# A change to a kernel

A Trainium2 kernel in Tile. Each change is traced through the code before it is run; then its result is given, and at the end why.

## The inputs

From the reference program:

~~~python
D_MODEL = 1024
BATCH = 1
SEQ = 1024
DEPTH = 2
GLA_HEADS = 4
GLA_DK = 64
GLA_DV = 128
GLA_GATE_RANK = 16
GLA_TAU = 16.0
GLA_CHUNK = 64
MLA_HEADS = 4
MLA_NOPE = 128
MLA_ROPE = 64
MLA_V = 128
MLA_Q_RANK = 256
MLA_KV_RANK = 128
ROPE_THETA = 10000.0
ATTN_BLOCK = 128
D_GLA = GLA_HEADS * GLA_DV
D_MLA = MLA_HEADS * MLA_V
D_MIX = D_GLA + D_MLA
D_FF = 4 * D_MODEL
N_MOD = 6
RMS_EPS = 1e-6
IN_SIZES = (GLA_HEADS * GLA_DK, GLA_HEADS * GLA_DK, D_GLA, D_GLA, GLA_GATE_RANK,
            MLA_Q_RANK, MLA_KV_RANK, MLA_ROPE)
D_IN = sum(IN_SIZES)
DEPTH_2 = 1
CHUNK = 64
EPS = 1e-6
D_MIX_2 = D_MODEL
HEAD_DIM = 64
A_WIDTH = 3 * D_MIX_2 // 8
A_HEADS = A_WIDTH // HEAD_DIM
A_BLOCK = 128
B_WIDTH = 3 * D_MIX_2 // 8
B_HEADS = B_WIDTH // HEAD_DIM
CONV_WIDTH = 4
LRU_C = 8.0
C_WIDTH = D_MIX_2 - A_WIDTH - B_WIDTH
C_GROUP_DIM = 16
C_GROUPS = C_WIDTH // C_GROUP_DIM
C_STATE = 64
OFF_A_U = 0
OFF_A_V = OFF_A_U + A_WIDTH
OFF_B_X = OFF_A_V + A_WIDTH
N_GROUPS = 4
TOP_K = 2
def setup_inputs(seed=0):
    out = dict(first_inputs(seed))
    for name, value in second_inputs(seed + 1).items():
        if name != "x":
            out[name + "_2"] = value
    return out
def setup_inputs(seed=0):
    import zlib
    import numpy as np
    out = dict(_drawn_inputs(seed))
    spreads = {}
    factors = {'gla_out_norm': 5.075,
     'q_a_norm': 8.0,
     'kv_a_norm': 7.131,
     'q_norm_nope': 8.0,
     'k_norm_nope': 8.0,
     'q_norm_rope': 8.0,
     'k_norm_rope': 8.0,
     'norm_mix_g_2': 4.18,
     'a_v_norm_g_2': 8.0,
     'a_spatial_b_2': 8.0,
     'b_conv_b_2': 4.822,
     'b_rg_b_2': 8.0,
     'b_ig_b_2': 8.0,
     'c_a_re_2': 8.0,
     'c_glu_b_2': 8.0,
     'mix_out_norm_g_2': 5.119,
     'norm_ffn_g_2': 4.619,
     'router_group_b_2': 7.712,
     'router_expert_b_2': 23.343,
     'final_norm_g_2': 8.302}
    for name, (base, spread) in spreads.items():
        noise = np.random.default_rng([zlib.crc32(name.encode()), seed]).standard_normal(out[name].shape)
        drawn = base * np.exp(spread * noise) if base else spread * noise
        out[name] = jnp.asarray(drawn.astype(out[name].dtype))
    for name, factor in factors.items():
        out[name] = (out[name] * factor).astype(out[name].dtype)
    return out
~~~

## The kernel

This version passes the check below. Parts that the changes do not touch are left out, as marked.

~~~python
import numpy as np
from contextlib import ExitStack
import concourse.bass as bass
import concourse.tile as tile
from concourse import mybir
F32 = mybir.dt.float32
F32R = mybir.dt.float32r
I32 = mybir.dt.int32
AF = mybir.ActivationFunctionType
OP = mybir.AluOpType
AX = mybir.AxisListType
PSUM = bass.MemoryType.PSUM
DRAM = bass.MemoryType.DRAM
D = 1024
S = 1024
HALF = 512
EPS = 1e-6
NT = 8
# ... lines 19 to 25 left out
GLA_LEVELS = (64, 32, 16, 8, 4, 2, 1)
def host_constants():
    p = np.arange(128)
    c = {}
    c["k_ident"] = np.eye(128, dtype=np.float32)
    lv = []
    for m in GLA_LEVELS:
# ... lines 33 to 48 stand in the diff
class Base:
    def __init__(self, nc, tc, ctx, I):
        self.nc, self.tc, self.ctx, self.I = nc, tc, ctx, I
        e = ctx.enter_context
        self.cp = e(tc.tile_pool(name="cp", bufs=1))
        self.sb = e(tc.tile_pool(name="sb", bufs=1))
        self.pp = e(tc.tile_pool(name="pp", bufs=1, space=PSUM))
        self.dr = e(tc.tile_pool(name="dr", bufs=1, space=DRAM))
        self.cnt = {"X": 8, "Y": 8, "Z": 8, "M": 8, "e": 1, "t2": 4, "tg": 7, "a2": 4, "rl": 3, "bt": 4, "wr": 2, "wh": 2, "wl": 2}
        self.pcnt = {"ps": 4, "pS": 3, "pO": 1}
        self.R = ("X", "Y", "Z", "M")
# ... lines 60 to 64 left out
    def pg(self, tag, shape=(128, 1024), dt=F32):
        return self.sb.tile(list(shape), dt, tag=tag, name=self.nm(tag), bufs=self.cnt[tag])
    def t2(self, tag="t2", shape=(128, 512), dt=F32):
        return self.pg(tag, shape, dt)
    def ps(self, tag="ps", shape=(128, 512), dt=F32):
        return self.pp.tile(list(shape), dt, tag=tag, name=self.nm(tag), bufs=self.pcnt[tag])
    def small(self, tag, shape, dt=F32, bufs=4):
        return self.sb.tile(list(shape), dt, tag=tag, name=self.nm(tag), bufs=bufs)
    def const(self, name, shape, dt=F32):
        return self.cp.tile(list(shape), dt, tag=name, name=name)
    def load_const(self, name, src, shape, dt=F32, eng=None):
        t = self.const(name, shape, dt)
        (eng or self.nc.scalar).dma_start(t, src)
        return t
    def mm(self, out, lhsT, rhs, start=True, stop=True):
        self.nc.tensor.matmul(out, lhsT, rhs, start=start, stop=stop)
    def mm3(self, out, terms):
        n = len(terms)
        for i, (wh, wl, xh, xl) in enumerate(terms):
# ... lines 84 to 92 left out
    def act(self, *a, **k):
# ... lines 94 to 97 left out
        with self.tc.issue_after(self.tab):
            r = self.nc.scalar.activation(*a, **k)
        self.tab_ins.append(r.ins)
        return r
    def split(self, src, hi, lo):
        self.nc.scalar.activation(hi, src, AF.Copy)
        self.nc.vector.tensor_sub(lo, src, hi)
    def wpage(self, pieces, a, b, eng=None):
        raw = self.pg("wr", (128, a, b))
        for sel, src in pieces:
            self.last_w = (eng or self.nc.sync).dma_start(sel(raw) if sel else raw, src)
        hi, lo = self.pg("wh", (128, a, b), F32R), self.pg("wl", (128, a, b), F32R)
        self.split(raw, hi, lo)
        return hi, lo
    def wcols(self, w, c0, n=128):
        k = w.shape[0] // 128
        return self.wpage([(None, w[:, c0:c0 + n].rearrange("(k p) c -> p k c", p=128))], k, n)
    def rinv(self, psum, n, out, u=None):
        nc = self.nc
        if u is not None:
            self.act(u, psum, AF.Ln, scale=1.0 / n, bias=self.eps)
            self.act(u, u, AF.Exp, scale=-0.5)
            nc.scalar.activation(out, u, AF.Square)
            nc.vector.scalar_tensor_tensor(out, psum, n * EPS, out, op0=OP.add, op1=OP.mult)
            nc.vector.tensor_scalar(out, out, -0.5 / n, 1.5, op0=OP.mult, op1=OP.add)
            nc.vector.tensor_mul(out, out, u)
            return
        self.act(out, psum, AF.Ln, scale=1.0 / n, bias=self.eps)
        self.act(out, out, AF.Exp, scale=-0.5)
# ... lines 127 to 133 stand in the diff
        nc.vector.memset(self.eps, EPS)
        self.one = self.ones[:, 0:1]
    def sigmoid_(self, out, x):
        self.act(out, x, AF.Exp, scale=-1.0)
        self.act(out, out, AF.Ln, bias=self.one)
        self.act(out, out, AF.Exp, scale=-1.0)
class Block1(Base):
    def setup_block1(self):
        nc = self.nc
        self.hmask = self.const("hmask", (128, 2))
        self.hbias = self.const("hbias", (128, 2))
        for a in range(2):
            for r in range(2):
# ... lines 147 to 194 stand in the diff
        for j in js:
            p = self.ps("pO")
            for q in range(2):
                c0 = j * 1024 + q * 512
                acc = self.t2("rl")
                for kk in range(8 // kn):
                    raw = self.pg(tags[kk % len(tags)], (128, kn, 512))
                    r0 = 128 * kn * kk
                    nc.sync.dma_start(raw, I["w_ada"][l, r0:r0 + 128 * kn, c0:c0 + 512].rearrange("(k p) c -> p k c", p=128))
                    for i in range(kn):
                        kt = kn * kk + i
                        c = self.cnd[:, kt:kt + 1]
                        if kt == 0:
                            nc.vector.tensor_scalar_mul(acc, raw[:, i, :], c)
                        else:
                            nc.vector.scalar_tensor_tensor(acc, raw[:, i, :], c, acc, op0=OP.mult, op1=OP.add)
                    yield
                for i in range(4):
                    self.mm(p[:, 4 * q + i:4 * q + i + 1], acc[:, 128 * i:128 * i + 128], self.one)
            m = mod[:, 8 * j:8 * j + 8]
# ... lines 215 to 245 stand in the diff
        if spill:
            nc.gpsimd.dma_start(self.xd[kt][:, hf * HALF:hf * HALF + HALF], x)
        if kt == 0:
            self.sq = [self.t2("bt")]
            nc.scalar.activation(self.sq[0], x, AF.Square)
            return
        sq = self.t2()
        nc.scalar.activation(sq, x, AF.Square)
        if kt < NT - 1:
# ... lines 255 to 283 stand in the diff
            self.h[hf].append((hi, lo))
    def adaptive(self, l, j):
        return lambda kt: self.modc(l, j + 1, kt), lambda kt: self.modc(l, j, kt)
    def rope_tables(self):
        nc, I = self.nc, self.I
        pi = self.pg("wl", dt=I32)
        nc.gpsimd.dma_start(pi, I["positions"].to_broadcast([128, 1024]))
        fr = self.load_const("freq", I["k_freq"], (128, 1), eng=nc.gpsimd)
        ang = self.pg("wl")
        nc.vector.tensor_copy(ang, pi)
        nc.vector.tensor_scalar_mul(ang, ang, fr)
        k = self.pg("wh")
        magic = 12582912.0
        nc.vector.tensor_scalar_mul(k, ang, float(np.float32(1.0 / (2 * np.pi))))
# ... lines 298 to 300 left out
        c2 = float(np.float32(np.round((2 * np.pi - c1) * 2 ** 22) / 2 ** 22))
        c3 = float(np.float32(2 * np.pi - c1 - c2))
        self.two_pi = (c1, c2, c3)
        for c in self.two_pi:
            nc.vector.scalar_tensor_tensor(ang, k, -c, ang, op0=OP.mult, op1=OP.add)
        pic = float(np.float32(3.1415925))
# ... lines 307 to 309 left out
        hs = [slice(0, HALF), slice(HALF, S)]
        hp = self.hp = self.const("hp", (128, 1))
        nc.vector.memset(hp, float(np.float32(np.pi / 2)))
# ... lines 313 to 317 left out
        self.snd = self.dr.tile([128, 1024], F32, tag="snd", name="snd")
        self.csd = self.dr.tile([128, 1024], F32, tag="csd", name="csd")
        self.rope_sc = sn, cs
        with self.tc.issue_after(last.ins):
            with self.tc.issue_after(self.silu_ins.ins):
                nc.scalar.preload_act_table_set("natural_log_exp_and_others")
    def proj(self, page, hf, p, m=128):
        wh, wl = page
        self.mm3(p, [(wh[:, kt, :m], wl[:, kt, :m], *self.h[hf][kt]) for kt in range(NT)])
# ... lines 327 to 334 left out
    def mixer(self, l, side=None):
        nc, I = self.nc, self.I
        X, H0, H1, W = self.R
        lc = self.lc[l]
        w = I["w_in"][l]
        HS = [slice(0, HALF), slice(HALF, S)]
        def aside(n):
            if side is not None:
# ... lines 343 to 361 stand in the diff
                nc.vector.tensor_copy(raw[i][hf], p)
                aside(1)
                yield
        gq = [self.pg(X) for _ in range(2)]
        gk = [self.pg(X) for _ in range(2)]
        ready = set()
        def qk_units(T):
            for dst, c00, sc in ((gq, 0, 0.125), (gk, 256, 1.0)):
                page = self.wcols(w, c00 + 128 * T)
                for hf in range(2):
                    p = self.ps()
                    self.proj(page, hf, p)
                    nc.scalar.activation(dst[T][:, HS[hf]], p, AF.Copy, scale=sc)
                    aside(1)
                    yield
            ready.add(("qk", T))
# ... lines 378 to 383 left out
        def norms(hf):
            for srcs, dh, dl, gain, n in (((raw[0][hf], raw[1][hf]), mqh, mql, lc["qa"], 256),
                                          ((raw[2][hf],), [mkh], [mkl], lc["kva"], 128)):
                p = self.ps("pS")
                for i, t in enumerate(srcs):
                    sq = self.t2()
                    nc.scalar.activation(sq, t, AF.Square)
                    self.mm(p, self.ones, sq, start=(i == 0), stop=(i == len(srcs) - 1))
# ... lines 392 to 397 left out
        def decays(hf):
            wg = self.t2("rl", (128, 256))
            nc.gpsimd.dma_start(wg[64:80], I["w_gate_up"][l])
            for T in range(2):
                p = self.ps("pS")
# ... lines 403 to 411 left out
                for c in range(4):
                    cc = slice(128 * c, 128 * c + 128)
# ... lines 414 to 417 left out
        def pe_units():
            ppe = self.wpage([(lambda r, k=k: r[:, k, :].rearrange("p (h c) -> p h c", c=64), wq[:, k, :, 128:192]) for k in range(2)], 2, 256)
            for hf in range(2):
                p = self.ps()
                self.mm(p, self.dup[0:64, :], tga[hf][0:64, :])
                nc.scalar.activation(kpe[:, HS[hf]], p, AF.Copy)
                for i in range(2):
                    cc = slice(128 * i, 128 * i + 128)
                    p = self.ps()
                    self.mm3(p, [(ppe[0][:, k, cc], ppe[1][:, k, cc], mqh[k][:, HS[hf]], mql[k][:, HS[hf]]) for k in range(2)])
                    nc.scalar.activation(qpe[i][:, HS[hf]], p, AF.Copy)
                yield
            ready.add("pe")
        def ropes():
            while "pe" not in ready:
                yield
            for hf in range(2):
                cs = self.t2("rl")
                sn = self.t2("rl")
                nc.gpsimd.dma_start(cs, self.csd[:, HS[hf]])
                nc.gpsimd.dma_start(sn, self.snd[:, HS[hf]])
                for page, gain in ((kpe, lc["kr"]), (qpe[0], lc["qr"]), (qpe[1], lc["qr"])):
                    t = page[:, HS[hf]]
                    u, r = self.t2(), self.t2()
                    nc.scalar.activation(u, t, AF.Square)
                    p = self.ps("pS")
                    self.mm(p, self.blk, u)
                    self.rinv(p, 64, r, u)
                    nc.vector.scalar_tensor_tensor(t, t, gain, r, op0=OP.mult, op1=OP.mult)
                    self.mm(p, self.rot, t)
                    nc.vector.tensor_mul(u, p, sn)
# ... lines 449 to 458 stand in the diff
        gv = [self.pg(X) for _ in range(4)]
        def gv_units(hf):
            accs = [self.ps() for _ in range(4)]
            for k2 in range(4):
                wh, wl = self.wpage([(None, w[k2 * 256:k2 * 256 + 256, 512:1024].rearrange("(k p) c -> p k c", p=128))], 2, 512)
                for i in range(4):
                    ts = slice(i * 128, i * 128 + 128)
                    for j in range(2):
                        kt = 2 * k2 + j
                        hi, lo = self.h[hf][kt]
                        self.mm(accs[i], hi[:, ts], wh[:, j, :], start=(kt == 0), stop=False)
                        self.mm(accs[i], hi[:, ts], wl[:, j, :], start=False, stop=False)
                        self.mm(accs[i], lo[:, ts], wh[:, j, :], start=False, stop=(kt == 7))
                aside(1)
                yield
            for i in range(4):
                t = hf * 4 + i
                nc.vector.tensor_copy(gv[t // 2][:, (t % 2) * 512:(t % 2) * 512 + 512], accs[i])
            ready.add(("gv", hf))
# ... lines 478 to 481 left out
        def gla_in(hf, T):
            while ("qk", T) not in ready:
                yield
            hs = HS[hf]
            b = bt[T][hf]
            q, k = gq[T][:, hs], gk[T][:, hs]
            qm = [self.t2("tg") for _ in range(2)]
# ... lines 489 to 491 left out
            for a in range(2):
                p = self.ps("pS")
                for c in range(4):
                    cc = slice(128 * c, 128 * c + 128)
# ... lines 496 to 499 left out
            for li, m in enumerate(GLA_LEVELS):
# ... lines 501 to 512 left out
                eng = nc.gpsimd if li % 2 else nc.vector
# ... lines 514 to 516 left out
                p = self.ps("pS")
                for c in range(4):
                    self.mm(p[:, 128 * c:128 * c + 128].rearrange("p (a t) -> p a t", a=2), P[:, 128 * c:128 * c + 128], Rq[:, :, 64 * c:64 * c + 64])
                for a in range(2):
                    dst = att[a].rearrange("p (c n u m) -> p c n u m", c=4, u=2, m=m)[:, :, :, 1, :]
                    src = p.rearrange("p (c a n m) -> p c a n m", c=4, a=2, m=m)[:, :, a, :, :]
# ... lines 523 to 525 left out
        def gla_out(hf, T):
# ... lines 527 to 540 left out
            pkd = self.ps("pS")
# ... lines 542 to 550 left out
            for cp in range(2):
                po = self.ps("pS" if cp else "pO")
                for c in (2 * cp, 2 * cp + 1):
                    t = hf * 4 + c
                    cc = slice(128 * c, 128 * c + 128)
# ... lines 556 to 561 left out
                        pst = self.ps("pS", (128, 128))
# ... lines 563 to 570 left out
                sq = self.t2("tg")
                nc.scalar.activation(sq, po, AF.Square)
                pss = self.ps("pS")
# ... lines 574 to 576 left out
                nc.vector.scalar_tensor_tensor(r, po, lc["go"], r, op0=OP.mult, op1=OP.mult)
# ... lines 578 to 581 left out
        def go_units():
            for e in range(4):
                page = self.wcols(w, 1024 + 128 * e)
# ... lines 585 to 611 left out
        def mla_steps():
# ... lines 613 to 627 left out
            def mla_up(head):
                qn = self.pg(H1)
                kn = self.pg(H1)
                ups[head] = qn, kn
                for hf in range(2):
                    for dst, gain, terms in (
# ... lines 634 to 638 left out
                        sq = self.t2()
# ... lines 640 to 649 left out
            def attn_a(head, qb):
                qn, kn = ups[head]
# ... lines 652 to 661 left out
                    p = self.ps("ps" if live[0] else "pS")
# ... lines 663 to 679 left out
            def attn_b(head, qb, state_):
                prs, st = state_
                if qb % 4 == 0:
                    outs[head] = self.ps("pS" if live[0] else "pO"), self.t2("t2" if live[0] else "tg")
# ... lines 684 to 697 left out
                nc.scalar.activation(on[:, oc], out[:, oc], AF.Copy, scale=st[:, 5:6])
                if qb % 4 == 3:
# ... lines 700 to 704 left out
                    for j in range(4):
                        nc.tensor.transpose(pt[:, 128 * j:128 * j + 128], on[:, 128 * j:128 * j + 128], self.ident)
                    self.split(pt, mh[i][:, HS[hf]], ml[i][:, HS[hf]])
            items = [(h, q) for h in range(4) for q in range(8)]
            gates = [(h, hf) for h in range(4) for hf in range(2)]
            queue = []
            for i, it in enumerate(items):
# ... lines 712 to 715 left out
                queue.append((*it, attn_a(*it)))
                while len(queue) > (LAG1 if live[0] else LAG2):
                    attn_b(*queue.pop(0))
                if not live[0] and i % 2 and gates:
                    gla_gate(*gates.pop(0))
                yield
            for q in queue:
                attn_b(*q)
            assert not live[0]
            for g in gates:
# ... lines 726 to 731 stand in the diff
        for hf in range(2):
# ... lines 733 to 739 stand in the diff
                self.x_done(ct, hf, False)
            self.norm_T(hf, *self.adaptive(l, 3))
    def norm_T(self, hf, s1, sh):
        nc = self.nc
        V, G, ACT = nc.vector, nc.gpsimd, nc.scalar
        hs = slice(hf * HALF, hf * HALF + HALF)
        p = self.ps("pS")
        for i, t in enumerate(self.sq):
            self.mm(p, self.ones, t, start=(i == 0), stop=(i == 1))
        r = self.t2()
        self.rinv(p, D, r)
        def normed(kt, tag):
            a = self.t2(tag)
            V.scalar_tensor_tensor(a, self.x[kt][:, hs], s1(kt), r, op0=OP.mult, op1=OP.mult)
            ACT.activation(a, a, AF.Identity, bias=sh(kt))
            return a
        def put(op, src, page, eng):
            if page:
                pg = self.pg(page, dt=F32R)
                hi, lo = pg[:, 0:HALF], pg[:, HALF:]
            else:
                n = 2 * len(self.B.get(op, ()))
                hi, lo = (self.t2("tg" if n + i < 7 else "a2", dt=F32R) for i in range(2))
            ACT.activation(hi, src, AF.Copy)
            eng.tensor_sub(lo, src, hi)
            self.B.setdefault(op, []).append((hi, lo))
        if hf == 0:
            self.B, self.f0 = {}, []
            for kt in range(NT):
# ... lines 769 to 785 left out
    def mlp(self, l, following, side=None, early=None):
        nc, I = self.nc, self.I
        V, G, ACT = nc.vector, nc.gpsimd, nc.scalar
        HS = [slice(0, HALF), slice(HALF, S)]
# ... lines 790 to 796 left out
        def page(srcs):
# ... lines 798 to 827 left out
        for u in range(NPRE + 1):
            if u < NPRE:
                raw = self.pg("wr", (128, 8, 128))
# ... lines 831 to 839 left out
        def seven(K, js, fin, m1=None):
# ... lines 841 to 843 left out
            s1, s2, s4 = (self.t2("a2", (128, n, 128)) for _ in range(3))
# ... lines 845 to 869 left out
        raws = 0
        for u in range(16):
            K = []
            for k in range(2):
                raw = self.pg(("wr", "wr", "e")[raws % 3], (128, 4, 256))
# ... lines 875 to 937 left out
        def plain(f0, A, W, hfs, last=False, then=None):
            nonlocal nps
            acts, n = [], len(A)
            for i in range(n):
                raw = self.pg(W)
# ... lines 943 to 948 left out
            for hs in hfs:
                for q in range(4):
                    wh, wl = self.wpage([(None, wd[128 * f0:128 * (f0 + n), 256 * q:256 * q + 256].rearrange("(k p) c -> p k c", p=128))], n, 256)
                    for ct in (2 * q, 2 * q + 1):
                        cc = slice(128 * (ct % 2), 128 * (ct % 2) + 128)
                        for hf in hs:
                            p = self.ps(("ps", "pS")[nps % 7 % 2])
# ... lines 956 to 967 left out
        for j1, d, js in sorted(units):
            ready(j1)
            K = []
            for t in range(2):
                raw = self.pg("wr", (128, len(js), 256))
# ... lines 973 to 985 left out
class Block2(Block1):
    def setup_block2(self):
        nc, I = self.nc, self.I
        g = nc.gpsimd
        d = self.c2 = {}
        col = lambda a, n: a.rearrange("(k p) -> p k", p=128)
        t = self.const("cols2", (128, 33))
        c = 0
        for n, s, k in (("nm", "norm_mix_g_2", 8), ("vg", "a_v_norm_g_2", 3), ("cb", "b_conv_b_2", 3),
                        ("rb", "b_rg_b_2", 3), ("ib", "b_ig_b_2", 3), ("lam", "b_lambda_2", 3),
                        ("mo", "mix_out_norm_g_2", 8), ("gb", "c_glu_b_2", 2)):
            d[n] = t[:, c:c + k]
            g.dma_start(d[n], I[s][0].rearrange("(k p) -> p k", p=128))
            c += k
        t = self.const("c2cw", (128, 3, 4))
        for k in range(4):
            g.dma_start(t[:, :, k], I["b_conv_w_2"][0, k].rearrange("(t p) -> p t", p=128))
        d["cw"] = t
        d["R"] = self.const("c2R", (128, 8))
        dd = self.s5d = {}
        for n in ("xr", "xi", "yr", "yi", "pc", "ps"):
            dd[n] = self.dr.tile([128, 8, 128], F32, tag="s5" + n, name="s5" + n)
        dd["k"] = self.dr.tile([16, 16, 240], F32, tag="s5k", name="s5k")
        dd["m"] = self.dr.tile([128, 16, 128], F32, tag="s5m", name="s5m")
    def norm2(self):
        return lambda kt: self.c2["nm"][:, kt:kt + 1], None
    def s5_prep(self):
        nc, I = self.nc, self.I
        V, G, ACT = nc.vector, nc.gpsimd, nc.scalar
        dq = nc.gpsimd
        W = self.t2("tg", (128, 64, 8))
# ... lines 1017 to 1034 left out
        for _ in range(3):
# ... lines 1036 to 1043 left out
        V.tensor_copy(self.c2["R"], En[:, 8, :])
# ... lines 1045 to 1083 left out
        qr, qi = new(), new()
# ... lines 1085 to 1106 left out
        ct = self.t2("tg", (128, 2, 8, 16))
# ... lines 1108 to 1114 left out
        p = self.ps("pO")
# ... lines 1116 to 1122 left out
        lv = lambda t, lo, T0: t[:, lo:lo + 8, T0:T0 + 4].rearrange("p n t -> p t n")[:, :, :, None].to_broadcast([128, 4, 8, 16])
        mid = lambda t, i, T0: t[:, i, T0:T0 + 4, :][:, :, None, :].to_broadcast([128, 4, 8, 16])
        yp = {}
        kps = [self.ps("pS", (32, 512)) for _ in range(2)]
# ... lines 1127 to 1138 left out
                p = self.ps("pO")
# ... lines 1140 to 1212 left out
        raw = [self.pg(self.R[3]) for _ in range(2)]
# ... lines 1214 to 1221 left out
                p = self.ps("pS")
# ... lines 1223 to 1234 left out
        nc, I = self.nc, self.I
# ... lines 1236 to 1245 left out
            p = self.ps("pS")
# ... lines 1247 to 1253 left out
        ub = [self.ps("pS") for _ in range(2)]
        for T in range(4):
# ... lines 1256 to 1260 left out
        vr, vi, t1, t2 = (self.t2("tg") for _ in range(4))
# ... lines 1262 to 1267 left out
        wr, wi = self.t2("tg"), self.t2("tg")
        for T in range(4):
# ... lines 1270 to 1275 left out
        dr, di = sr[:, :, 1:128], si[:, :, 1:128]
        G.memset(sr[:, :, 0:1], 0.0)
        G.memset(si[:, :, 0:1], 0.0)
        t1, t2 = self.t2("tg"), self.t2("tg")
# ... lines 1280 to 1290 left out
            p = self.ps("pS")
# ... lines 1292 to 1306 left out
            p = self.ps("pS")
# ... lines 1308 to 1318 left out
        nc, I = self.nc, self.I
# ... lines 1320 to 1322 left out
        for hf in range(2):
            hs = slice(HALF * hf, HALF * hf + HALF)
            for j in range(2):
                p = self.ps("pS")
# ... lines 1327 to 1333 left out
    def lru_prep(self):
# ... lines 1335 to 1337 left out
        W = self.const("c2lw", (128, 4, 3))
# ... lines 1339 to 1356 left out
        nc, I = self.nc, self.I
# ... lines 1358 to 1370 left out
            p = self.ps("pS")
# ... lines 1372 to 1404 left out
                    p = self.ps("pS")
# ... lines 1406 to 1431 left out
        ss = self.ps("pO")
# ... lines 1433 to 1440 left out
        hs = slice(HALF * hf, HALF * hf + HALF)
# ... lines 1442 to 1448 left out
            p = self.ps("pS")
# ... lines 1450 to 1459 left out
            p = self.ps("pS")
# ... lines 1461 to 1467 left out
        hs = slice(HALF * hf, HALF * hf + HALF)
        ss = self.ps("pS")
# ... lines 1470 to 1480 left out
    def mixer2(self):
        nc, I = self.nc, self.I
        V, G, ACT = nc.vector, nc.gpsimd, nc.scalar
        A, B, C, W = self.R
        w = I["w_in_2"][0]
        HS = [slice(0, HALF), slice(HALF, S)]
        GELU, LNEXP = "gelu_apprx_tanh_and_others", "natural_log_exp_and_others"
        def proj3(dst, c0, act, fn, hfs=(0, 1)):
# ... lines 1489 to 1538 left out
        def project(hf, after=lambda q: None):
# ... lines 1540 to 1575 left out
ORDER = (6, 0, 7, 2, 8, 3, 9, 10, 4, 11, 12, 5, 13, 14, 15, 1)
# ... lines 1577 to 1589 left out
class Block3(Block2):
    def setup_block3(self):
        nc, I = self.nc, self.I
# ... lines 1593 to 1601 left out
        nc, I = self.nc, self.I
# ... lines 1603 to 1606 left out
        self.before = pack[:, 0:128]
# ... lines 1608 to 1619 left out
        wr = self.wrt = pack[:, 160:320].rearrange("p (k e) -> p k e", e=20)
# ... lines 1621 to 1635 left out
        self.lt = self.ps("pO", (128, 8, 20))
# ... lines 1637 to 1642 left out
        hs = slice(HALF * hf, HALF * hf + HALF)
        if q == 0:
            self.rp = self.ps("pS")
        for kt in range(4 * q, 4 * q + 4):
# ... lines 1647 to 1653 left out
            p = self.ps("pS")
# ... lines 1655 to 1672 left out
    def moe_route(self):
        nc, I = self.nc, self.I
        V, G, ACT = nc.vector, nc.gpsimd, nc.scalar
        A, B, C, W = self.R
        keep = ("ga0", "ga1")
        scratch = []
        def sm(n, shape, dt=F32):
# ... lines 1680 to 1728 left out
        pc = self.ps("pS", (128, 512))
# ... lines 1730 to 1732 left out
        pp = self.ps("pS", (128, 512))
# ... lines 1734 to 1746 left out
        iota16, eye = iota[0:16, 0:16], self.ident[0:16, 0:16]
# ... lines 1748 to 1779 left out
        sf, blk, lane = sm("sf", (128, 16)), sm("blk", (128, 16)), sm("lane", (128, 16))
# ... lines 1781 to 1803 left out
        pe = self.ps("pS", (128, 512))
# ... lines 1805 to 1844 left out
    def gather_x(self, idx):
        nc = self.nc
        rows = self.pg("wr")
        self.last_gather = nc.gpsimd.indirect_dma_start(out=rows, out_offset=None, in_=self.hnd,
                                     in_offset=bass.IndirectOffsetOnAxis(ap=idx, axis=0))
        hi, lo = self.pg(self.R[2], (128, 8, 128), F32R), self.pg(self.R[2], (128, 8, 128), F32R)
        for q in range(2):
            p = self.ps("pO")
# ... lines 1853 to 1858 left out
    def weight(self, src, pool=False, after=None):
        nc = self.nc
        raw = self.pg(self.R[1], (128, 2, 512))
# ... lines 1862 to 1865 left out
        hi, lo = self.pg(self.R[0], (128, 2, 512), F32R), self.pg(self.R[0], (128, 2, 512), F32R)
# ... lines 1867 to 1869 left out
    def gate_up(self, ev, xs, pool=0, after=None):
        nc, I = self.nc, self.I
        n = len(xs)
        g = [self.ps("pS") for _ in range(n)]
        u = [self.ps() for _ in range(n)]
        for k2 in range(4):
            for name, acc in (("expert_w_gate_2", g), ("expert_w_up_2", u)):
                wh, wl = self.weight(I[name][0][bass.ds(ev, 1), 256 * k2:256 * k2 + 256, :], k2 < pool, after)
                for b in range(n):
                    xh, xl = xs[b]
# ... lines 1880 to 1884 left out
        hs = []
# ... lines 1886 to 1895 left out
            p = self.ps("pO")
# ... lines 1897 to 1902 left out
    def down(self, ev, ht, store):
        nc, I = self.nc, self.I
        for q in range(2):
            pages = [self.weight(I["expert_w_down_2"][0][bass.ds(ev, 1), 256 * k2:256 * k2 + 256, 512 * q:512 * q + 512]) for k2 in range(2)]
            for b, (hi, lo) in enumerate(ht):
                y = self.ps()
                for f in range(4):
                    wh, wl = pages[f // 2]
# ... lines 1911 to 1920 left out
    def moe_experts(self):
        nc, I = self.nc, self.I
# ... lines 1923 to 1930 left out
        xs, prev = gather(ORDER[0]), None
        first = self.last_gather.ins
        for n, r in enumerate(ORDER):
# ... lines 1934 to 1942 left out
            prev, xs = (r, ev, hs), coming
# ... lines 1944 to 1954 left out
    def moe_combine(self, out):
        nc, I = self.nc, self.I
# ... lines 1957 to 1961 left out
        for t in range(8):
            x = self.xt[t]
            for k in range(2):
                y = self.pg(self.R[1])
                G.indirect_dma_start(out=y, out_offset=None, in_=self.ysd,
                                     in_offset=bass.IndirectOffsetOnAxis(ap=self.slot[k][:, t:t + 1], axis=0))
                V.scalar_tensor_tensor(x, y, self.ga[k][:, t:t + 1], x, op0=OP.mult, op1=OP.add)
            sq = self.pg(self.R[2])
            first = ACT.activation(sq, x, AF.Square, accum_out=s[:, t:t + 1])
            if t == 0:
                self.tab_ins = [first.ins]
                self.table("natural_log_exp_and_others")
            c = slice(t, t + 1)
# ... lines 1975 to 1977 left out
            else:
                ACT.activation(x, x, AF.Copy, scale=r[:, c])
                G.tensor_mul(x, x, fg)
            nc.sync.dma_start(out[128 * t:128 * t + 128, :], x)
class Model(Block3):
# ... lines 1983 to 1985 left out
        self.moe_route()
        self.moe_experts()
        self.moe_overflow()
        self.moe_combine(out)
    def block1(self):
        self.setup_consts()
# ... lines 1992 to 2006 stand in the diff
    def side1(self):
        self.table("silu_and_others")
        yield from self.s5_prep()
        self.table("sigmoid_and_others")
        self.lru_prep()
        self.table("natural_log_exp_and_others")
# ... lines 2013 to 2022 stand in the diff
    I = {n: nc.dram_tensor(n, a.shape, mybir.dt.from_np(a.dtype), kind="ExternalInput").ap() for n, a in arrays.items()}
    out = nc.dram_tensor("out_0_dram", (1, S, D), F32, kind="ExternalOutput").ap()
    with tile.TileContext(nc, schedule_with_timeline_sim=True) as tc:
        with ExitStack() as ctx:
            Model(nc, tc, ctx, I).run(out[0])
    r = run_bass_kernel_spmd(nc, [arrays], core_ids=[0])
    return r.results[0]["out_0_dram"]
~~~

## The check

Each version is built for the chip and then run in the instruction-level simulator with its race detector on. The run must end, and the outputs must be finite and agree with the reference within bounds. A version can fail by a data race, a semaphore race, a deadlock, NaN or inf, wrong values, a read of memory that it has not written, or a refusal by the build. The simulator fills memory that was never written with NaN and refuses most reads of bytes that still belong to an earlier tile. Tile gives a tile its slot at its first write; tiles of one tag take their slots in the order in which the code first writes them, while other ready work may be reordered; a deadlock over slots is found when the kernel is built.

## Change 1, to the kernel above

~~~diff
--- before.py
+++ after.py
@@ -33,16 +33,16 @@
         up = np.arange(128)[np.arange(128) % (2 * m) >= m]
         same = (p[:, None] // (2 * m)) == (p[None, :] // (2 * m))
         lv.append((same & (p[:, None] % (2 * m) < m))[:, up])
-    c["k_levels"] = np.stack(lv, 1).astype(np.float32)
-    c["k_causal"] = np.where(p[None, :] <= p[:, None], 0.0, -1e30).astype(np.float32)
+    c["k_levels"] = np.stack(lv, 1).astype(np.int8)
+    causal = np.where(p[None, :] <= p[:, None], 0.0, -1e30)
     rot = np.zeros((128, 128), np.float32)
     for b in range(2):
         for i in range(32):
             rot[64 * b + 32 + i, 64 * b + i] = -1.0
             rot[64 * b + i, 64 * b + 32 + i] = 1.0
-    c["k_rot"] = rot
-    c["k_dup"] = (p[:, None] % 64 == p[None, :] % 64).astype(np.float32)
-    c["k_blk"] = (p[:, None] // 64 == p[None, :] // 64).astype(np.float32)
+    dup = p[:, None] % 64 == p[None, :] % 64
+    blk = p[:, None] // 64 == p[None, :] // 64
+    c["k_sq"] = np.concatenate([np.eye(128), rot, dup, blk, causal], 1).astype(np.float32)
     inv = 10000.0 ** (-np.arange(0, 64, 2) / 64.0)
     c["k_freq"] = np.tile(inv, 4).astype(np.float32)[:, None]
     return c
@@ -127,7 +127,6 @@
     def setup_consts(self):
         nc = self.nc
         I = self.I
-        self.ident = self.load_const("ident", I["k_ident"], (128, 128))
         self.ones = self.const("ones", (128, 128))
         nc.vector.memset(self.ones, 1.0)
         self.eps = self.const("eps", (128, 1))
@@ -147,48 +146,28 @@
                 rs = slice(64 * r, 64 * r + 64)
                 nc.vector.memset(self.hmask[rs, a:a + 1], 1.0 if a == r else 0.0)
                 nc.vector.memset(self.hbias[rs, a:a + 1], 0.0 if a == r else -1e4)
-        self.xd = [self.dr.tile([128, 1024], F32, tag=f"xd{i}", name=f"xd{i}") for i in range(NT)]
+        self.xs = [self.dr.tile([128, 1024], F32, tag=f"xd{i}", name=f"xd{i}") for i in range(NT)]
         self.sgd = [self.dr.tile([128, 1024], F32, tag=f"sgd{i}", name=f"sgd{i}") for i in range(4)]
         self.god = [self.dr.tile([128, 1024], F32, tag=f"god{i}", name=f"god{i}") for i in range(4)]
         self.hd = [self.dr.tile([128, 1024], F32, tag=f"hd{i}", name=f"hd{i}") for i in range(32)]
-        self.lc = [{"mod": self.const(f"mod{l}", (128, 48))} for l in range(2)]
+        self.lc = []
+        for l in range(2):
+            d = {"mod": self.load_const(f"mod{l}", self.I["l_ada"][l], (128, 48))}
+            t = self.load_const(f"cols{l}", self.I["l_cols"][l], (128, 10))
+            for n, c, k in (("qa", 0, 2), ("kva", 2, 1), ("qn", 3, 1), ("kn", 4, 1), ("go", 5, 1), ("bg", 6, 2), ("qr", 8, 1), ("kr", 9, 1)):
+                d[n] = t[:, c:c + k]
+            self.lc.append(d)
     def load_block1(self):
-        nc, I = self.nc, self.I
-        g = nc.sync
-        for l, d in enumerate(self.lc):
-            t = self.const(f"cols{l}", (128, 10))
-            c = 0
-            for n, s, k in (("qa", "q_a_norm", 2), ("kva", "kv_a_norm", 1), ("qn", "q_norm_nope", 1), ("kn", "k_norm_nope", 1),
-                            ("go", "gla_out_norm", 1), ("bg", "b_gate", 2)):
-                d[n] = t[:, c:c + k]
-                g.dma_start(d[n], I[s][l].rearrange("(k p) -> p k", p=128))
-                c += k
-            for n, s in (("qr", "q_norm_rope"), ("kr", "k_norm_rope")):
-                d[n] = t[:, c:c + 1]
-                for i in range(2):
-                    g.dma_start(t[64 * i:64 * i + 64, c:c + 1], I[s][l].rearrange("(p k) -> p k", k=1))
-                c += 1
-        self.rot = self.load_const("rot", I["k_rot"], (128, 128), eng=g)
-        self.dup = self.load_const("dup", I["k_dup"], (128, 128), eng=g)
-        self.blk = self.load_const("blk", I["k_blk"], (128, 128), eng=g)
-        lv = self.t2("t2", (128, 7, 64))
-        g.dma_start(lv, I["k_levels"])
-        self.levels = self.const("levels", (128, 7, 64), mybir.dt.int8)
-        nc.vector.tensor_copy(self.levels, lv)
-        self.causal = self.load_const("causal", I["k_causal"], (128, 128), eng=g)
+        I = self.I
+        sq = self.load_const("sq", I["k_sq"], (128, 640), eng=self.nc.sync)
+        self.ident, self.rot, self.dup, self.blk, self.causal = (sq[:, 128 * i:128 * i + 128] for i in range(5))
+        self.levels = self.load_const("levels", I["k_levels"], (128, 7, 64), mybir.dt.int8, self.nc.sync)
     def cond(self):
         nc, I = self.nc, self.I
         c = self.const("c", (128, 8))
-        nc.scalar.dma_start(c, I["c"][0].rearrange("(k p) -> p k", p=128))
+        nc.scalar.dma_start(c, I["l_c"])
         self.cnd = self.const("cnd", (128, 8))
         self.silu_ins = nc.scalar.activation(self.cnd, c, AF.Silu)
-    def ada_bias(self, l):
-        nc = self.nc
-        br = self.t2("rl", (48, 128))
-        nc.scalar.dma_start(br, self.I["b_ada"][l].rearrange("(k p) -> k p", p=128))
-        p = self.ps("pO")
-        nc.tensor.transpose(p[:, 0:48], br, self.ident[0:48, 0:48])
-        nc.vector.tensor_copy(self.lc[l]["mod"], p[:, 0:48])
     def ada_steps(self, l, js, tags=("wr",), kn=2):
         nc, I = self.nc, self.I
         mod = self.lc[l]["mod"]
@@ -215,31 +194,49 @@
             nc.vector.scalar_tensor_tensor(m, p[:, 0:8], 1.0 if j in (1, 4) else 0.0, m, op0=OP.add, op1=OP.add)
     def modc(self, l, j, kt):
         return self.lc[l]["mod"][:, 8 * j + kt:8 * j + kt + 1]
-    def load_x(self):
+    def start(self):
         nc, I = self.nc, self.I
-        x = I["x"][0]
         self.x = [self.pg(self.R[0]) for _ in range(NT)]
-        for hf in range(2):
-            rows = []
+        self.xd = [I["l_x"][128 * kt:128 * kt + 128] for kt in range(NT)]
+        self.load_x(0)
+        self.raws = [[], []]
+        for q in range(2):
+            for j in range(2):
+                for kk in range(4):
+                    raw = self.pg(self.R[2 + q], (128, 2, 512))
+                    c0 = 1024 * j + 512 * q
+                    nc.sync.dma_start(raw, I["w_ada"][0, 256 * kk:256 * kk + 256, c0:c0 + 512].rearrange("(k p) c -> p k c", p=128))
+                    self.raws[q].append(raw)
+            self.low = [self.low_load(0, q, i) for i in range(2)] if q == 0 else self.low
+        self.load_x(1)
+        for kt in range(NT):
+            self.x_done(kt, 0, False, nc.gpsimd)
+    def load_x(self, hf):
+        hs = slice(hf * HALF, hf * HALF + HALF)
+        for kt in range(NT):
+            self.nc.sync.dma_start(self.x[kt][:, hs], self.xd[kt][:, hs])
+    def low_load(self, l, kh, i):
+        c0, n = ((0, 208), (208, 256))[i]
+        raw = self.pg("wr", (128, 4, n))
+        self.last_w = self.nc.sync.dma_start(raw, self.I["l_low"][l, 512 * kh:512 * kh + 512, c0:c0 + n].rearrange("(k p) c -> p k c", p=128))
+        return raw
+    def ada_first(self, q):
+        nc = self.nc
+        if q == 0:
+            self.adp = self.ps("pO")
+        mod = self.lc[0]["mod"]
+        for j in range(2):
+            acc = self.t2("rl")
+            for kt in range(8):
+                raw, c = self.raws[q][4 * j + kt // 2][:, kt % 2, :], self.cnd[:, kt:kt + 1]
+                if kt == 0:
+                    nc.vector.tensor_scalar_mul(acc, raw, c)
+                else:
+                    nc.vector.scalar_tensor_tensor(acc, raw, c, acc, op0=OP.mult, op1=OP.add)
             for i in range(4):
-                r = self.pg(self.R[3])
-                t = hf * 4 + i
-                nc.scalar.dma_start(r, x[t * 128:t * 128 + 128, :])
-                rows.append(r)
-            for kt in range(NT):
-                p = self.ps()
-                for i in range(4):
-                    nc.tensor.transpose(p[:, 128 * i:128 * i + 128], rows[i][:, kt * 128:kt * 128 + 128], self.ident)
-                dst = self.x[kt][:, hf * HALF:hf * HALF + HALF]
-                nc.scalar.activation(dst, p, AF.Copy)
-                self.x_done(kt, hf, False, nc.gpsimd)
-            self.norm_half(hf, *self.adaptive(0, 0))
-        with self.tc.issue_after(self.last_lo.ins):
-            for kt in range(NT):
-                nc.gpsimd.dma_start(self.xd[kt], self.x[kt])
-            for dst, src in zip((self.snd, self.csd), self.rope_sc):
-                for i in range(2):
-                    nc.gpsimd.dma_start(dst[:, HALF * i:HALF * i + HALF], src[i])
+                self.mm(self.adp[:, 8 * q + 4 * j + i:8 * q + 4 * j + i + 1], acc[:, 128 * i:128 * i + 128], self.one)
+            m = mod[:, 8 * j + 4 * q:8 * j + 4 * q + 4]
+            nc.vector.scalar_tensor_tensor(m, self.adp[:, 8 * q + 4 * j:8 * q + 4 * j + 4], float(j), m, op0=OP.add, op1=OP.add)
     def x_done(self, kt, hf, spill, eng=None):
         nc = self.nc
         x = self.x[kt][:, hf * HALF:hf * HALF + HALF]
@@ -255,29 +252,30 @@
             (eng or nc.vector).tensor_add(self.sq[0], self.sq[0], sq)
         else:
             self.sq.append(sq)
-    def norm_half(self, hf, s1, sh):
+    def norm_half(self, hf, s1, sh, kts=range(NT)):
         nc = self.nc
         hs = slice(hf * HALF, hf * HALF + HALF)
-        p = self.ps("pS")
-        for i, t in enumerate(self.sq):
-            self.mm(p, self.ones, t, start=(i == 0), stop=(i == 1))
-        r = self.t2()
-        self.rinv(p, D, r)
-        if hf == 0:
-            self.h = [None, None]
-        self.h[hf] = []
-        for kt in range(NT):
+        if kts[0] == 0:
+            p = self.ps("pS")
+            for i, t in enumerate(self.sq):
+                self.mm(p, self.ones, t, start=(i == 0), stop=(i == 1))
+            self.r = self.t2()
+            self.rinv(p, D, self.r)
+            if hf == 0:
+                self.h = [None, None]
+            self.h[hf] = []
+        for kt in kts:
             pg = self.pg(self.R[1 + hf], dt=F32R)
             hi, lo = pg[:, 0:HALF], pg[:, HALF:]
             a = self.t2()
-            nc.vector.scalar_tensor_tensor(a, self.x[kt][:, hs], s1(kt), r, op0=OP.mult, op1=OP.mult)
+            nc.vector.scalar_tensor_tensor(a, self.x[kt][:, hs], s1(kt), self.r, op0=OP.mult, op1=OP.mult)
             if sh is None:
                 nc.scalar.activation(hi, a, AF.Copy)
                 (nc.gpsimd if kt % 2 else nc.vector).tensor_sub(lo, a, hi)
             elif kt % 2:
                 nc.scalar.activation(a, a, AF.Identity, bias=sh(kt))
                 nc.scalar.activation(hi, a, AF.Copy)
-                self.last_lo = nc.gpsimd.tensor_sub(lo, a, hi)
+                nc.gpsimd.tensor_sub(lo, a, hi)
             else:
                 nc.scalar.activation(hi, a, AF.Identity, bias=sh(kt))
                 nc.vector.scalar_tensor_tensor(lo, a, sh(kt), hi, op0=OP.add, op1=OP.subtract)
@@ -343,19 +341,18 @@
                 for _ in range(n):
                     with self.tc.issue_after(self.last_w.ins):
                         next(side, None)
-        wk = w.rearrange("(k p) c -> p k c", p=128)
+        wlow = I["l_low"][l]
         tga = [None, None]
         raw = [[None, None] for _ in range(3)]
         def low_units(hf):
-            pa = self.wpage([(lambda r: r[:, :, 0:64], wk[:, :, 1936:2000]),
-                             (lambda r: r[:, :, 64:80], wk[:, :, 1536:1552])], 8, 80)
+            pa = self.wcols(wlow, 0, 80)
             p = self.ps()
             self.proj(pa, hf, p[0:80, :], 80)
             tga[hf] = self.t2("tg")
             nc.scalar.activation(tga[hf][0:80, :], p[0:80, :], AF.Copy)
             yield
-            for i, c0 in enumerate((1552, 1680, 1808)):
-                page = self.wcols(w, c0)
+            for i in range(3):
+                page = self.wcols(wlow, 80 + 128 * i)
                 p = self.ps()
                 self.proj(page, hf, p)
                 raw[i][hf] = self.t2("tg")
@@ -449,10 +446,38 @@
                     nc.gpsimd.tensor_mul(t, t, cs)
                     nc.gpsimd.tensor_add(t, t, u)
                     yield
-        for _ in low_units(0):
-            pass
+        def low_first():
+            accs = [self.ps() for _ in range(4)]
+            for kh in range(2):
+                pages = []
+                for i, r in enumerate(self.low if kh == 0 else [self.low_load(0, kh, i) for i in range(2)]):
+                    hi, lo = self.pg("wh", tuple(r.shape), F32R), self.pg("wl", tuple(r.shape), F32R)
+                    nc.scalar.activation(hi, r, AF.Copy)
+                    nc.gpsimd.tensor_sub(lo, r, hi)
+                    pages += [(hi, lo, 0, 80), (hi, lo, 80, 128)] if i == 0 else [(hi, lo, 0, 128), (hi, lo, 128, 128)]
+                self.ada_first(kh)
+                self.norm_half(0, *self.adaptive(0, 0), range(4 * kh, 4 * kh + 4))
+                for p, (hi, lo, c0, n) in zip(accs, pages):
+                    for k in range(4):
+                        xh, xl = self.h[0][4 * kh + k]
+                        cc = slice(c0, c0 + n)
+                        self.mm(p[:n], hi[:, k, cc], xh, start=(kh + k == 0), stop=False)
+                        self.mm(p[:n], hi[:, k, cc], xl, start=False, stop=False)
+                        self.mm(p[:n], lo[:, k, cc], xh, start=False, stop=(kh == 1 and k == 3))
+            for kt in range(NT):
+                self.x_done(kt, 1, False, nc.gpsimd)
+            self.norm_half(1, *self.adaptive(0, 0))
+            tga[0] = self.t2("tg")
+            nc.scalar.activation(tga[0][0:80, :], accs[0][0:80, :], AF.Copy)
+            for i in range(3):
+                raw[i][0] = self.t2("tg")
+                nc.vector.tensor_copy(raw[i][0], accs[i + 1])
         if l == 0:
+            low_first()
             self.load_block1()
+        else:
+            for _ in low_units(0):
+                pass
         chain = lambda *gs: (s for g in gs for s in g)
         self.weave((low_units(1), 1), (chain(norms(0), decays(0)), 1))
         self.weave((qk_units(0), 1), (chain(norms(1), decays(1)), 1))
@@ -726,6 +751,7 @@
                 gla_gate(*g)
         self.weave((chain(qk_units(1), gv_units(0), pe_units(), gv_units(1), go_units(), mla_steps()), NB_), (gla_steps(), NA), (ropes(), 1))
         aside(1000)
+        xd, self.xd = self.xd, self.xs
         self.x = [self.pg(H1) for _ in range(NT)]
         self.R = (H1, W, X, H0)
         mixed = [[(mh[k][:, HS[hf]], ml[k][:, HS[hf]]) for k in range(8)] for hf in range(2)]
@@ -733,7 +759,7 @@
             for ct in range(8):
                 wh, wl = self.wcols(I["w_out"][l], 128 * ct)
                 xo = self.t2("rl")
-                nc.gpsimd.dma_start(xo, self.xd[ct][:, HS[hf]])
+                nc.gpsimd.dma_start(xo, xd[ct][:, HS[hf]])
                 p = self.ps()
                 self.mm3(p, [(wh[:, k, :], wl[:, k, :], *mixed[hf][k]) for k in range(8)])
                 nc.vector.scalar_tensor_tensor(self.x[ct][:, HS[hf]], p, self.modc(l, 2, ct), xo, op0=OP.mult, op1=OP.add)
@@ -1992,15 +2018,10 @@
         self.setup_block1()
         self.cond()
         self.rope_tables()
-        self.ada_bias(0)
-        for _ in self.ada_steps(0, (0, 1), (self.R[1], self.R[2])):
-            pass
-        self.load_x()
+        self.start()
         self.mixer(0, self.ada_steps(0, range(2, 6)))
-        with self.tc.issue_after(self.last_lo.ins):
-            self.setup_block2()
+        self.setup_block2()
         self.setup_block3()
-        self.ada_bias(1)
         self.mlp(0, self.adaptive(1, 0), None, self.ada_steps(1, range(6), ("bt",), 1))
         self.mixer(1)
         self.mlp(1, self.norm2(), self.side1())
@@ -2013,10 +2034,22 @@
         yield
         yield from self.mixer2_load()
         yield from self.moe_load()
+def layout(a):
+    a = dict(a)
+    col = lambda v: v.reshape(-1, 128).T
+    both = lambda v: np.concatenate([v, v])[:, None]
+    a["l_x"] = a.pop("x")[0].T
+    a["l_c"] = col(a.pop("c")[0])
+    a["l_ada"] = np.stack([col(v) for v in a.pop("b_ada")])
+    names = ("q_a_norm", "kv_a_norm", "q_norm_nope", "k_norm_nope", "gla_out_norm", "b_gate")
+    a["l_cols"] = np.stack([np.concatenate([col(a[n][l]) for n in names] + [both(a[n][l]) for n in ("q_norm_rope", "k_norm_rope")], 1)
+                            for l in range(2)])
+    a["l_low"] = np.concatenate([a["w_in"][:, :, 1936:2000], a["w_in"][:, :, 1536:1936]], 2)
+    return {n: np.ascontiguousarray(v) for n, v in a.items()}
 def kernel(**inputs):
     import concourse.bacc as bacc
     from concourse.bass_utils import run_bass_kernel_spmd
-    arrays = {n: np.ascontiguousarray(a) for n, a in inputs.items()}
+    arrays = layout({n: np.asarray(a) for n, a in inputs.items()})
     for consts in (host_constants(), host_constants2(), host_constants3()):
         arrays.update({n: np.ascontiguousarray(a) for n, a in consts.items()})
     nc = bacc.Bacc("TRN2", target_bir_lowering=False, num_devices=1)
~~~

### Trace

1. Hunks in order.
   - host_constants: `k_levels` becomes int8. `k_sq` [128,640] packs ident, rot, dup, blk and causal.
   - setup_consts: the `ident` load goes.
   - setup_block1: DRAM tiles `xd*` are held as `self.xs`. `mod` and `cols` are loaded from `l_ada` and `l_cols`.
   - load_block1: one `sq` load, five slices and an int8 `levels` load. `ada_bias` goes.
   - load_x: replaced by `start`, `load_x(hf)`, `low_load` and `ada_first`. These touch tags X, Z, M, wr, rl and PSUM pO, and through `x_done` also bt and t2. The removed tail stored `self.x` to `self.xd` and `rope_sc` to `snd`/`csd`.
   - norm_half: takes `kts`, keeps `self.r`, drops `last_lo`.
   - mixer: `l_low` weights, `low_first` with four `ps` banks, `xd` swapped for `self.xs`.
   - block1: new call order. `layout` builds the new inputs.

2. Host shapes. `col(b_ada[l])` of 6144 values gives [128,48], so `l_ada` is [2,128,48]. The columns of `l_cols` are 2+1+1+1+1+2+1+1 = 10, and the slice offsets 0,2,3,4,5,6,8,9 match that order. `l_low` has 64+400 = 464 columns: 0:64 are the old 1936:2000, 64:80 the old 1536:1552, and 80, 208, 336 start the old 1552, 1680, 1808. `low_load` takes 208 and then 256 columns, which are pages 80+128 and 128+128. The layout agrees.

3. Is `levels` a casting DMA on the sync queue? The Trainium skill's DMA page allows a cast only from GpSimd. Here `k_levels` is `np.int8` and the tile is `mybir.dt.int8`, so no cast occurs. `ident` is now first defined in `load_block1`, after `low_first()`. The matmuls printed in `low_first` and `ada_first` use `self.ones` and `self.one`, set in setup_consts, so nothing there needs `ident` early.

4. Slots in `start`. `self.x` takes the 8 X slots. For q=0, j=0,1 and kk=0..3 give 8 pages in `self.R[2]` = Z. Then two `wr` pages fill its 2 slots, and q=1 gives 8 pages in M. Each raw is 2·512·4 = 4096 bytes, and a low page is at most 4·256·4 = 4096 bytes. `h[0]` goes to Y. `h[1]` goes to `self.R[2]` = Z, after `ada_first(0)` has issued the last reads of the Z raws. Does `h[1]` wait on a later consumer of Z? No: every Z raw reader is in `ada_first(0)`, emitted before `self.norm_half(1, ...)`.

5. `low_first`, kh=0: both `wr` pages are split into two `wh` and two `wl`, filling 2 and 2 slots. The 4·4 groups of three matmuls release them. For kh=1 the comprehension writes two more `wr` pages, whose earlier readers are the kh=0 Copy and `tensor_sub`. The new `wh` and `wl` wait on kh=0 matmuls already emitted. No cycle appears. `self.r` holds one of 4 `t2` slots across both halves, leaving three for `a`, each released by its own `lo` subtraction.

6. PSUM. `accs` holds all 4 `ps` banks, the norm uses `pS`, and `adp` uses `pO`. In `ada_first`, q=0 writes columns 0..7 and q=1 writes 8..15 with start=True each time. By the skill's PSUM page `first_mm` clears bits and not data, and each column is a single matmul, so no partial sum is lost. Each `accs` tile owns its bank: start at kh=0,k=0, stop at kh=1,k=3. The middle trip kh=1,k=0 has start False. These sums are sound.

7. Modulation. For q=1, j=1, c0 = 1024+512 = 1536. The result goes to `mod[:, 12:16]` with `float(j)` = 1.0 added. `norm_half(..., range(4,8))` then reads `modc(0,1,4..7)` = columns 12..15 and `modc(0,0,4..7)` = 4..7. They are written before they are read.

8. Residual. `self.xd[kt]` is now `I["l_x"][128*kt:...]`, an input, and `xo` of layer 0 loads from it. Afterwards `self.xd = self.xs`, so later `x_done` spills go to the DRAM tiles. In layer 1, `xd` is `self.xs`, filled by those spills where `spill` is true; the call in the MLP lies in left-out lines. The removed store of `self.x` to `self.xd` is therefore replaced.

9. The other removed store is `for dst, src in zip((self.snd, self.csd), self.rope_sc): ... nc.gpsimd.dma_start(dst[:, HALF*i:HALF*i+HALF], src[i])`. Who writes `snd` and `csd` now? `rope_tables` creates them with `self.snd = self.dr.tile(...)` and `self.csd = self.dr.tile(...)`, and the next line only keeps `self.rope_sc = sn, cs`. After that comes the table preload. Lines 313 to 317 precede the creation of these tiles, so they cannot fill them. `start`, `load_x(hf)`, `ada_first`, `low_first` and `load_block1` contain no reference to `snd`, `csd` or `rope_sc`.

10. Could an unchanged left-out line fill them? The old code stored them in `load_x`, and no printed line does so now. Hunk offsets also show no further edit: old 284 maps to new 282, and the mixer hunk is old 343 to new 341, so `rope_tables` is untouched.

11. Who reads them? `ropes()` has `nc.gpsimd.dma_start(cs, self.csd[:, HS[hf]])` and `nc.gpsimd.dma_start(sn, self.snd[:, HS[hf]])`. For hf=0 that is columns 0:512, for hf=1 512:1024, in both layers. The generator is woven unconditionally, and its gate `ready.add("pe")` is reached in `pe_units`. All 128·1024 values of each table are therefore read with no writer. The loads feed `tensor_mul(u, p, sn)` and `tensor_mul(t, t, cs)`, so `kpe` and `qpe` depend on those bytes.

12. Remaining place: the `last_lo` users printed are all removed. `last_w` is set by `low_load` before `aside` runs.

13. Ranking: the one certain fault is the lost store of the rope tables, met in `mixer(0)` on every schedule. It should appear as a read of never-written DRAM bytes; if that read were let through, NaN would follow from the same bytes. The slot, PSUM and layout checks gave nothing earlier. The forecast is a failure by an unwritten read.

Verdict before the run: it reads memory that it has not written, or goes out of bounds (chance of passing: 4 in 100).

### Result

The version produced NaN or inf.

~~~text
NonfiniteError: csd_167 has 65536 nan elements, 100%
~~~

## Trying a fix

Steps 9 and 11 found this. `csd_167` is the `csd` tile; 65536 = 128·512 is one `HS[hf]` half, 100% NaN. `snd` lost its store likewise. A repair must write both before `ropes()`; storing where `rope_sc` is set lets its tiles go earliest.

~~~diff
--- before.py
+++ after.py
@@ -317,4 +317,7 @@
         self.csd = self.dr.tile([128, 1024], F32, tag="csd", name="csd")
         self.rope_sc = sn, cs
+        for dst, src in zip((self.snd, self.csd), self.rope_sc):
+            for i in range(2):
+                nc.gpsimd.dma_start(dst[:, HALF * i:HALF * i + HALF], src[i])
         with self.tc.issue_after(last.ins):
             with self.tc.issue_after(self.silu_ins.ins):
~~~

Four stores of 128 by 512 fill both tables, and Tile orders the loads in `ropes()` behind them. The sources now stay alive only until stores traced before `start`, so a cycle over slots is unlikely, although their tags stand in left-out lines. The remaining risk is a second fault hidden behind the NaN, in the new order of `low_first` or in the early `setup_block2`. A pass is likely. Chance of passing: 83 in 100.

The patched version passed the check.

The run confirms that the four stores cure the fault and that no second fault that the check can see hid behind the NaN; the patched version was not run on a chip. It keeps the whole change, adds only the four stores and the order that their data need, and leaves out the old hold behind `last_lo`. `snd` lost its writer in the same removed loop and is mended too, though no run tested its stores alone.

## Why change 1 failed

The deciding rule comes from the code: `self.dr.tile(...)` creates a DRAM tile and writes nothing, so every byte that is loaded from it needs an earlier store. Before the change, the `zip` loop in `load_x` protected the loads in `ropes()`. The NaN fill belongs to the simulator; a chip would be harmed too, since by the code `kpe` and `qpe` would be multiplied by whatever HBM held (not run).

The trace in hindsight. The trace had the right cause, but the kind of failure that it put first was not the one met. Steps 9 and 11 decided it and hold. Step 13 is false in "It should appear as a read of never-written DRAM bytes": the check reported nonfinite data, which the same step held only as its second possibility. Step 10 rested partly on left-out lines, through hunk offsets (284 to 282, 343 to 341) that recount correctly; the result settles that no unseen line had filled the half of `csd` that was read. Step 3 is inexact in its operands: the matmuls written in `low_first` itself take `hi`, `lo`, `xh` and `xl`, and `self.ones` enters there only through `norm_half`; its conclusion that nothing printed there needs `ident` holds. The patched version's pass supports steps 4 to 7 in the build and the simulator only.

To carry over. When a routine is removed or replaced, list every store that it held, and check that each tensor that is still read has another writer or that its reads now go to another source. Here the reads of `xd` in layer 0 went to an input, while `snd` and `csd` were left without a writer.
